# A change to a kernel

A Trainium2 kernel in raw Bass. Each change is traced through the code before it is run; then its result is given, and at the end why.

## The inputs

From the reference program:

~~~python
D_MODEL = 2048
BATCH = 1
SEQ = 512
DEPTH = 1
DEC_BATCH = 8
DEC_SEQ = 4
PAST_LEN = 2048
PAGE_SIZE = 128
N_HEADS = 8
N_KV_HEADS = 4
Q_PER_KV = N_HEADS // N_KV_HEADS
HEAD_DIM = 64
ROT_DIM = HEAD_DIM // 4
ROPE_THETA = 500000.0
Q_BLOCK = 128
ATT_WIDTH = N_HEADS * 2 * HEAD_DIM
KV_WIDTH = N_KV_HEADS * 2 * HEAD_DIM
LRU_WIDTH = 1024
LRU_BLOCKS = 8
LRU_BLOCK_W = LRU_WIDTH // LRU_BLOCKS
CONV_W = 4
LRU_C = 8.0
N_KEYS = 128
N_EXPERTS = N_KEYS * N_KEYS
PEER_HEADS = 8
PEER_TOPK = 16
PEER_KEY_DIM = 256
PEER_HALF = PEER_KEY_DIM // 2
PEER_POS_BLOCK = 128
RMS_EPS = 1e-6
OFF_Q = ATT_WIDTH
OFF_K = OFF_Q + KV_WIDTH
OFF_V = OFF_K + KV_WIDTH
OFF_L = OFF_V + LRU_WIDTH
OFF_GA = OFF_L + D_MODEL
IN_WIDTH = OFF_GA + D_MODEL
kernel_name = 'hybrid_diffattn_rglru_peer_step'
F32 = jnp.float32
~~~

The reference program's inputs, by name, type and shape:

~~~text
x_prompt: float32 [1, 512, 2048]
x_sample: float32 [8, 4, 2048]
cache_k: float32 [1, 160, 128, 4, 128]
cache_v: float32 [1, 160, 128, 4, 128]
state_conv: float32 [1, 8, 3, 1024]
state_h: float32 [1, 8, 1024]
page_table: int32 [8, 16]
norm1_g: float32 [1, 2048]
w_in: float32 [1, 2048, 7168]
lambda_q1: float32 [1, 64]
lambda_k1: float32 [1, 64]
lambda_q2: float32 [1, 64]
lambda_k2: float32 [1, 64]
subln_g: float32 [1, 128]
conv_w: float32 [1, 4, 1024]
conv_b: float32 [1, 1024]
lru_wa: float32 [1, 8, 128, 128]
lru_ba: float32 [1, 1024]
lru_wx: float32 [1, 8, 128, 128]
lru_bx: float32 [1, 1024]
lru_lambda: float32 [1, 1024]
w_att_up: float32 [1, 1024, 2048]
w_lru_up: float32 [1, 1024, 2048]
w_out: float32 [1, 2048, 2048]
norm2_g: float32 [1, 2048]
peer_wq: float32 [1, 2048, 2048]
peer_k1: float32 [1, 128, 128]
peer_k2: float32 [1, 128, 128]
peer_u: float32 [1, 16384, 2048]
peer_v: float32 [1, 16384, 2048]
final_g: float32 [2048]
~~~

## The kernel

This version passes the check below. Parts that the changes do not touch are left out, as marked.

~~~python
from contextlib import ExitStack, contextmanager
import numpy as np
import concourse.bass as bass
from concourse import mybir
F32 = mybir.dt.float32
I32 = mybir.dt.int32
U32 = mybir.dt.uint32
ALU = mybir.AluOpType
ACT = mybir.ActivationFunctionType
AX = mybir.AxisListType
P = 128
D = 2048
DC = D // P
SEQ, NB, NT = 512, 8, 4
TB = SEQ // P
# ... lines 16 to 20 left out
LW, LB = 1024, 8
# ... lines 22 to 24 left out
SLOTS = PH * TOPK
HF = P // 2
EPS = 1e-6
LAM_INIT = 0.8 - 0.6 * float(np.exp(-0.3 * 0))
# ... lines 29 to 31 left out
C_ID, C_CAUSAL, C_NEW, C_COMB, C_CS, C_ISC, C_REP, C_IOTA, C_ONE, C_PAGE, C_SEL, C_TOK = (
    0, 128, 256, 384, 448, 528, 530, 562, 578, 706, 707, 723)
C_END = 727
def shape_constants():
# ... lines 36 to 39 left out
    bb, g, comp, r, t = p // 64, p // 16 % 4, p // 8 % 2, p // 4 % 2, p % 4
    key = np.arange(NS)
    for pair in range(NB // 2):
        seen = (key[None, :] // NT == (2 * pair + bb)[:, None]) & (key[None, :] % NT <= t[:, None])
# ... lines 44 to 62 left out
        self.eng, self.sem, self.base, self.n = eng, sem, 0, 0
    def did(self, ins):
        ins.then_inc(self.sem, 1)
        self.n += 1
        return ins
    def settle(self):
        self.eng.wait_ge(self.sem, self.base + self.n)
# ... lines 70 to 77 left out
def build_trunk(nc, io):
    with ExitStack() as ctx:
        def sem(name):
            return ctx.enter_context(nc.semaphore(name))
# ... lines 82 to 84 left out
        def at(off, words, spec=None, **dims):
            assert off + words <= AREA
            v = area[:, off:off + words]
            return v.rearrange(spec, **dims) if spec else v
        W_AT, X_AT, A_AT, L_AT, M_AT = 0, 16384, 25088, 29440, 33792
        R_AT = M_AT + 8704
        K_AT = AREA - 1500
# ... lines 92 to 96 left out
        const = at(K_AT, C_END)
        ident, causal = const[:, C_ID:C_ID + P], const[:, C_CAUSAL:C_CAUSAL + P]
        ones = const[:, C_ONE:C_ONE + P]
# ... lines 100 to 103 left out
        prmT = small(LB * 40, "p (n c) -> p n c", n=LB)
# ... lines 105 to 107 left out
        lam2 = small(2)
        neglam = small(1)
        csel = small(1)
        sp8 = small(LB)
        rowidx = small(2 * NB).bitcast(I32)
        stats = small(64)
        xs = at(M_AT, 5 * D, "p (b n) -> p b n", b=5)
        junk = at(L_AT, 2 * D, "p (b n) -> p b n", b=2)
        prm = at(44100, LW)
# ... lines 117 to 126 stand in the diff
        steps_g = Steps(nc.gpsimd, sem("pool_steps"))
        held = {e.engine: sem(f"held_{n}") for n, e in enumerate((nc.vector, nc.scalar, nc.gpsimd, nc.tensor, nc.sync))}
        def settle_apart(steps):
            wait_apart(steps.eng, steps.sem, steps.base + steps.n)
        def wait_apart(eng, s, value):
            eng.wait_ge(s, value)
            eng.sem_inc(held[eng.engine], 1)
# ... lines 134 to 138 left out
        w_in = io["w_in"][0].rearrange("(k p) n -> p k n", p=P)
        s_const, s_prm, s_lamq, s_pt = sem("const_in"), sem("prm_in"), sem("lamq_in"), sem("pages_in")
# ... lines 141 to 144 left out
        w_in_sem = [sem(f"w_slot{s}_in") for s in range(4)]
        s_lamw = sem("lam_parts")
        s_lame = sem("lam_exp")
        s_spl = [sem(f"softplus_{k}") for k in range(4)]
        def transposed_norm(k, src, dstT, gcol):
            nbank = 4 * 5
            def squares(act):
                if k == 0:
                    act.wait_ge(s_spl[3], 1)
# ... lines 154 to 172 left out
            def scale(v):
                v.wait_ge(s_sq, 5 * (k + 1))
                v.tensor_scalar(rstd, ssq, 1.0 / D, EPS, ALU.mult, ALU.add).then_inc(s_ms, 1)
# ... lines 176 to 203 left out
        s_wab = [sem(f"lru_w{a}_in") for a in range(2)]
# ... lines 205 to 207 left out
        def load_gates(sp_, a, n):
            for m, name in enumerate(("lru_wa", "lru_wx")):
                sp_.dma_start(wab[:, a, m, :], io[name].rearrange("l n i j -> (l n) i j")[n]).then_inc(s_wab[a], 16)
        squares, evac_scalar, scale, scale_block, evac_vector, turn = transposed_norm(0, xs, xnT, 0)
        xp = io["x_prompt"][0].rearrange("(b p) d -> b p d", p=P)
        xsm = io["x_sample"].rearrange("b t d -> (b t) d")
        with nc.Block() as block:
            @block.sync
            def _(sp_):
                for tb in range(5):
                    sp_.dma_start(xs[:rows(tb), tb, :], xp[tb] if tb < TB else xsm).then_inc(s_x[tb], 16)
                    if tb == 0:
                        sp_.dma_start(const, io["const"]).then_inc(s_const, 16)
                        sp_.dma_start(gains[0:16, :], io["norm1_g"][0].rearrange("(k p) -> k p", p=P)).then_inc(s_prm, 16)
                        sp_.dma_start(gains[16:32, :], io["norm2_g"][0].rearrange("(k p) -> k p", p=P)).then_inc(s_prm, 16)
                        sp_.dma_start(gains[32:33, :], io["subln_g"]).then_inc(s_prm, 16)
# ... lines 224 to 228 left out
            def _(act):
                act.dma_start(prm[0:24, :], io["state_conv"][0].rearrange("b j c -> (b j) c")).then_inc(s_prm, 16)
                act.dma_start(prm[24:32, :], io["state_h"][0]).then_inc(s_prm, 16)
                act.dma_start(prm[32:36, :], io["conv_w"][0]).then_inc(s_prm, 16)
                for r, name in enumerate(("conv_b", "lru_ba", "lru_bx", "lru_lambda")):
                    act.dma_start(prm[36 + r:37 + r, :], io[name]).then_inc(s_prm, 16)
                for r, name in enumerate(("lambda_q1", "lambda_k1", "lambda_q2", "lambda_k2")):
                    act.dma_start(lamq[:, r, :], io[name][0].partition_broadcast(P)).then_inc(s_lamq, 16)
                pages = io["page_table"]
                act.dma_start(pt, pages.rearrange("b g -> (b g)").partition_broadcast(P)).then_inc(s_pt, 16)
                squares(act)
# ... lines 240 to 247 stand in the diff
                scale(v)
                v.wait_ge(s_lamq, 64)
                for a in range(2):
                    ins = v.tensor_tensor_reduce(lamp[:, a, :], lamq[:, 2 * a, :], lamq[:, 2 * a + 1, :], 1.0, 0.0,
                                                 ALU.mult, ALU.add, stats[:, a:a + 1])
# ... lines 253 to 257 left out
                v.wait_ge(s_pT, 1)
                v.tensor_copy(prmT, PS[:, 6, 0:320].rearrange("p (n c) -> p n c", n=LB)).then_inc(s_pTe, 1)
# ... lines 260 to 311 stand in the diff
                pe.wait_ge(s_prm, 16 * 10)
                pe.transpose(PS[:, 7, 0:33], gains[0:33, :], ident[0:33, 0:33]).then_inc(s_gT, 1)
                for n in range(LB):
# ... lines 315 to 320 left out
        xlP = at(44032, LB * 515, "p (n t) -> p n t", n=LB)
        xlS = at(48152, LB * NB * 7, "p (n b j) -> p n b j", n=LB, b=NB)
# ... lines 323 to 329 left out
        hx = at(A_AT + 3248, NB)
        s_xl, s_xle, s_pad = sem("xl_tile"), sem("xl_evac"), sem("conv_rows")
# ... lines 332 to 337 left out
        with nc.Block() as block:
# ... lines 339 to 356 left out
            def _(pe):
# ... lines 358 to 370 left out
                pe.sem_inc(s_qkve, 2)
                pe.sem_inc(s_sig, 1)
                with pe.Fori(0, 4) as i:
                    for a in range(2):
# ... lines 375 to 386 left out
                            pe.matmul(PS[:, 6 + m, :], wab[:, a, m, :], xc[:, a, 0:SEQ], start=True, stop=True)
                            ins = pe.matmul(PS[:, m, 0:NS], wab[:, a, m, :], xc[:, a, SEQ:T], start=True, stop=True)
# ... lines 389 to 394 stand in the diff
                    act.wait_ge(s_xl, 2 * n + 2)
                    act.activation(xlP[:, n, 3 + HALF:515], PS[:, (2 * n + 1) % 4, 0:SEQ - HALF], ACT.Copy)
                    act.activation(xlS[:, n, :, 3:7], b_t(PS[:, (2 * n + 1) % 4, SEQ - HALF:HALF]),
                                   ACT.Copy).then_inc(s_xle, 1)
                def turn2(i, v_part):
                    for a in range(2):
                        for tb in range(5):
# ... lines 402 to 405 left out
                            else:
                                dst = qk[:rows(tb), tb, bass.ds(i * 512 + HC * a, HC)]
# ... lines 408 to 414 left out
                        act.wait_ge(s_la, i * 2 + a + 1)
                        act.activation(av, rg[:, a, :], ACT.Exp)
# ... lines 417 to 427 stand in the diff
                v.wait_ge(s_xle, 16)
                with steps_v.loop(4, 2 * 19) as i:
                    for a in range(2):
                        n = i * 2 + a
                        steps_v.did(v.tensor_copy(pnb[:, a, 0:7].unsqueeze(1), prmT[:, bass.ds(n, 1), 32:39]))
                        steps_v.did(v.tensor_copy(pnb[:, a, 7:8], sp8[:, bass.ds(n, 1)]))
                        steps_v.settle()
                        xs_in = [xlP[:, bass.ds(n, 1), j:j + SEQ] for j in range(CW)]
                        xs_smp = [xlS[:, bass.ds(n, 1), :, j:j + NT].rearrange("p a b t -> p (a b) t") for j in range(CW)]
                        oP, oS = xc[:, a, 0:SEQ].unsqueeze(1), b_t(xc[:, a, SEQ:T])
                        steps_v.did(v.tensor_scalar(oP, xs_in[0], pnb[:, a, 0:1], pnb[:, a, 4:5], ALU.mult, ALU.add))
                        steps_v.did(v.tensor_scalar(oS, xs_smp[0], pnb[:, a, 0:1], pnb[:, a, 4:5], ALU.mult, ALU.add))
                        for j in range(1, CW):
                            steps_v.settle()
                            if j < CW - 1:
                                steps_v.did(v.scalar_tensor_tensor(oP, xs_in[j], pnb[:, a, j:j + 1], oP, ALU.mult, ALU.add))
                                steps_v.did(v.scalar_tensor_tensor(oS, xs_smp[j], pnb[:, a, j:j + 1], oS, ALU.mult, ALU.add))
                            else:
                                v.scalar_tensor_tensor(oP, xs_in[j], pnb[:, a, j:j + 1], oP, ALU.mult, ALU.add)
                                v.scalar_tensor_tensor(oS, xs_smp[j], pnb[:, a, j:j + 1], oS, ALU.mult,
                                                       ALU.add).then_inc(s_xc, 1)
# ... lines 449 to 454 left out
                        v.scalar_tensor_tensor(th, uu, 1.0, th, ALU.add, ALU.mult).then_inc(s_tm, 1)
# ... lines 456 to 481 left out
        with nc.Block() as block:
            @block.vector
            def _(v):
# ... lines 485 to 488 left out
                for tb in range(5):
# ... lines 490 to 501 left out
                    v.tensor_tensor(t2, tmp[:, 2], tmp[:, 3], ALU.add).then_inc(s_rope, 1)
# ... lines 503 to 530 left out
            def _(sp_):
# ... lines 532 to 537 left out
                for tb in range(5):
                    sp_.wait_ge(s_rope, tb + 1)
                    store(sp_, kp[tb] if tb < TB else ks, qk[:rows(tb), tb, 1024:1536])
                sp_.wait_ge(s_lrow, 1)
                store(sp_, io["conv_sample"][0].rearrange("b j c -> (b j) c"), lastrows[0:24, :])
                store(sp_, io["h_sample"][0], lastrows[24:32, :])
                store(sp_, io["conv_prompt"][0, 0], lastrows[32:35, :])
                store(sp_, io["h_prompt"][0], lastrows[35:36, :])
# ... lines 546 to 550 left out
        qbd = at(39008, NB * NG * 64, "p (b g c) -> p b g c", b=NB, g=NG)
        kTn = at(44032, NG * NS, "p (g t) -> p g t", g=NG)
        s_qbd = sem("q_blockdiag")
        s_S, s_nb, s_p, s_dg = sem("scores"), sem("neg_max"), sem("exp"), sem("diagonals")
        s_wt, s_wte, s_pv, s_att = sem("weights_T"), sem("weights_T_sbuf"), sem("values"), sem("att_sbuf")
# ... lines 556 to 564 stand in the diff
                        for r in range(2):
                            col = 16 * g + 8 * c + 4 * r
                            steps_g.settle()
                            steps_g.did(g_.tensor_copy(qbd[64 * c:64 * c + 64, :, g, col:col + 4],
                                           qT[64 * c:64 * c + 64, 2 * g + r, SEQ:T].rearrange("p (b t) -> p b t", b=NB)))
                steps_g.settle()
                g_.tensor_copy(kTn, kT[:, :, SEQ:T]).then_inc(s_qbd, 1)
            @block.tensor
            def _(pe):
                def scores(it):
                    h, qb = its[it]
                    if it >= 3:
# ... lines 577 to 671 left out
        wTs = at(37920, 17 * 64, "p (j c) -> p j c", j=17)
        snew = at(44160, NS)
# ... lines 674 to 683 stand in the diff
                                      sem("sample_values"), sem("sample_att_sbuf"))
        s_vo, s_vt = sem("sample_values_sbuf"), sem("sample_values_T")
        PAIRS = NB // 2
        with nc.Block() as block:
            @block.gpsimd
            def _(g_):
                for pr in range(PAIRS):
# ... lines 691 to 712 stand in the diff
                        pe.wait_ge(s_wA, pr)
                        pe.wait_ge(s_wB, 2 * pr)
                    elif U >= 3:
                        pe.wait_ge((s_evA, s_evB)[(U - 3) % 2], (U - 3) // 2 + 1)
                    for j in range(4):
                        ins = pe.transpose(PS[:, 5 + U % 3, j * P:(j + 1) * P],
                                           kv[:, slot, (qd % 2) * 4 + j, g * P:(g + 1) * P], ident)
                    ins.then_inc(s_T, 1)
                def score(pr, n):
                    bb, u = n // 16, n % 16
# ... lines 723 to 727 left out
                    pe.matmul(PS[64 * bb:64 * bb + 64, qd, :], qbd[:, 2 * pr + bb, g, :], KTs[:, U % 4, :],
                              start=g == 0, stop=g == 3).then_inc(s_sc, 1)
                for pr in range(PAIRS):
# ... lines 731 to 737 left out
                    for bb in range(2):
                        for g in range(NG):
                            ins = pe.matmul(PS[64 * bb:64 * bb + 64, 4, 0:NS], qbd[:, 2 * pr + bb, g, :], kTn[:, g, :],
# ... lines 741 to 752 left out
                    pe.wait_ge(s_wB, 2 * (pr + 1))
                    for bb in range(2):
# ... lines 755 to 766 stand in the diff
                        for bb in range(2):
                            o = 32 * bb + 8 * g
# ... lines 769 to 779 left out
            def _(act):
                def copy(dst, src):
                    return act.activation(dst, src, ACT.Copy)
                for pr in range(PAIRS):
                    take_keys(act, copy, pr, 0, s_evA)
                    act.wait_ge(s_nbs, pr + 1)
                    act.activation(pS[:, 0:PAST].rearrange("p (a k) -> p a k", a=4), PS[:, 0:4, :], ACT.Exp, bias=sst[:, 3:4],
                                   scale=SC, accum_out=sst[:, 4:5])
# ... lines 788 to 845 left out
        with nc.Block() as block:
# ... lines 847 to 902 left out
            def _(v):
                v.sem_inc(s_mA, 4)
                v.sem_inc(s_mB, 4)
# ... lines 906 to 909 left out
                for r in range(2):
                    v.wait_ge(s_aps, 8 * (r + 1))
                    v.tensor_scalar(ars[:, SQW * r:SQW * (r + 1)].rearrange("p (k t) -> p k t", k=8), PS[:, :, 0:HALF],
                                    1.0 / P, EPS, ALU.mult, ALU.add).then_inc(s_ams, 1)
# ... lines 914 to 919 left out
                with steps_v.loop(NCH, 4) as i:
                    for x in range(4):
# ... lines 922 to 926 left out
                        v.tensor_tensor(dst, dst, sgl[:, x, :], ALU.add).then_inc(s_mB, 1)
# ... lines 928 to 930 left out
        def stream_pairs(sp_, src, tile_done, per, upto=NCH):
            with sp_.Fori(1, upto // 2) as i:
                for a in range(2):
                    wait_apart(sp_, tile_done, i * (2 * per) + per * (a - 1))
                    load_w(sp_, a, src[:, :, bass.ds(i * (2 * HC) + HC * a, HC)])
        with nc.Block() as block:
            @block.sync
            def _(sp_):
                for tb in range(5):
                    sp_.dma_start(h[:rows(tb), tb, :], xp[tb] if tb < TB else xsm).then_inc(s_xr, 16)
# ... lines 941 to 956 left out
            def _(v):
                v.sem_inc(s_hadd, 5)
                v.wait_ge(s_xr, 16 * 5)
                with v.Fori(0, NCH // 2) as i:
                    for a in range(2):
                        for tb in range(5):
                            v.wait_ge(s_o, i * 10 + 5 * a + tb + 1)
                            dst = h[:rows(tb), tb, bass.ds(i * (2 * HC) + HC * a, HC)]
                            v.tensor_tensor(dst, dst, PS[:rows(tb), tb, 0:HC], ALU.add).then_inc(s_hadd, 1)
# ... lines 966 to 970 left out
        squares, evac_scalar, scale, scale_block, evac_vector, turn = transposed_norm(1, h, xn2T, 16)
        with nc.Block() as block:
            @block.sync
            def _(sp_):
                for a in range(2):
                    sp_.dma_start(kk[:, a, :], io[f"peer_k{a + 1}"][0]).then_inc(s_kk, 16)
# ... lines 977 to 983 left out
            def _(v):
                scale(v)
# ... lines 986 to 998 left out
                for tb in range(5):
                    turn(pe, tb, xsc[:rows(tb), tb % 2, :])
# ... lines 1001 to 1010 stand in the diff
        idx = at(L_AT + 160, 160, "p (b u k) -> p b u k", b=5, u=2).bitcast(U32)
        idxf = at(L_AT + 320, 160, "p (b u k) -> p b u k", b=5, u=2)
# ... lines 1013 to 1015 left out
        selpf = at(L_AT + 800, 160, "p (a m) -> p a m", a=2)
        pick = at(L_AT + 960, 160, "p (a m) -> p a m", a=2)
# ... lines 1018 to 1020 left out
        eidS = at(L_AT + 1300, P).bitcast(I32)
# ... lines 1022 to 1028 left out
        with nc.Block() as block:
# ... lines 1030 to 1052 left out
            def _(act):
                act.sem_inc(s_qpe, 4)
                with act.Fori(0, NCH // 2) as i:
                    for a in range(2):
# ... lines 1057 to 1061 left out
                        act.activation(gexp, rel, ACT.Exp).then_inc(s_gexp, 1)
            @block.vector
            def _(v):
                did, settle = steps_v.did, lambda: settle_apart(steps_v)
                tiles = [(tb, u) for tb in range(5) for u in range(2)]
                for tb in range(5):
# ... lines 1068 to 1074 stand in the diff
                        did(v.max(vals[:, tb, u, 0:8], key_scores(tb, u)))
                    settle()
                    for tb, u in tiles:
                        did(v.max_index(idx[:, tb, u, 0:8], vals[:, tb, u, 0:8], key_scores(tb, u)))
                    for tb, u in tiles:
                        ins = v.match_replace(S2[:, tb, u, :], vals[:, tb, u, 0:8], key_scores(tb, u), -3e38)
                    ins.then_inc(s_l1, 1)
                    wait_apart(v, s_l1, head + 2)
                    for tb, u in tiles:
                        did(v.max(vals[:, tb, u, 8:16], S2[:, tb, u, :]))
# ... lines 1085 to 1093 stand in the diff
                        did(v.max(best[:, tb, 0:8], cand[:, tb]))
                    settle()
                    for tb in range(5):
                        did(v.max_index(sel[:, tb, 0:8], best[:, tb, 0:8], cand[:, tb]))
                    for tb in range(5):
                        did(v.match_replace(cand2[:, tb], best[:, tb, 0:8], cand[:, tb], -3e38))
                    settle()
                    for tb in range(5):
                        did(v.max(best[:, tb, 8:16], cand2[:, tb]))
                    settle()
                    for tb in range(5):
                        did(v.max_index(sel[:, tb, 8:16], best[:, tb, 8:16], cand2[:, tb]))
                    v.tensor_tensor(rel, best, best[:, :, 0:1].broadcast_to([P, 5, 16]), ALU.subtract).then_inc(s_rel, 1)
                    settle()
                    flat = sel.rearrange("p b k -> p (b k)")
                    did(v.tensor_scalar(selp[:, 0, :], flat, 4, None, ALU.logical_shift_right))
# ... lines 1110 to 1115 stand in the diff
                                            const[:, C_IOTA:C_IOTA + 16].unsqueeze(1).broadcast_to([P, 80, 16]), ALU.is_equal))
                        settle()
                        did(v.tensor_tensor(picked.rearrange("p (b k) i -> p b k i", b=5),
                                            eq.rearrange("p (b k) i -> p b k i", b=5),
                                            idxf[:, :, u, :].unsqueeze(2).broadcast_to([P, 5, 16, 16]), ALU.mult))
                        settle()
                        did(v.tensor_reduce(pick[:, u, :], picked, AX.X, ALU.add))
                    settle()
                    pk = pick.rearrange("p u (b k) -> p u b k", b=5)
                    did(v.scalar_tensor_tensor(eid[:, 0:SEQ].rearrange("p (b m) -> p b m", b=TB)[:, :, bass.ds(head * 16, 16)],
                                               pk[:, 0, 0:TB], float(NK), pk[:, 1, 0:TB], ALU.mult, ALU.add))
                    did(v.scalar_tensor_tensor(eidS[0:NS, bass.ds(head * 16, 16)], pk[0:NS, 0, TB], float(NK),
                                               pk[0:NS, 1, TB], ALU.mult, ALU.add))
                    v.wait_ge(s_gexp, head + 1)
                    did(v.tensor_reduce(gsum, gexp, AX.X, ALU.add))
                    settle()
                    did(v.reciprocal(gsum, gsum))
# ... lines 1133 to 1141 left out
                lo, hi, left, right = slice(0, HF), slice(HF, P), slice(P, P + HF), slice(P + HF, 2 * P)
                for tile, tmp in ((eid, cand[:, 0, 0:HF].bitcast(I32)), (gate, cand2[:, 0, 0:HF])):
# ... lines 1144 to 1149 left out
        RING = 8
        TURNS = SLOTS // RING
        S_TURNS = SLOTS // 4 // RING
        H_TURNS = TURNS // 2
        EARLY = P + HF
        V0 = TURNS + H_TURNS
# ... lines 1156 to 1163 stand in the diff
        ring = [at(s * D, D) for s in range(RING)]
        gfb = at(27968, D)
        Xn = at(30016, D)
        acts = at(32064, T)
        eidx = at(32608, LATE).bitcast(I32)
        Sb = [at(51232, LATE), at(32960, LATE)]
        xnB = at(33312, DC * LATE, "p (k t) -> p k t", k=DC)
# ... lines 1171 to 1173 left out
        stage = at(26624, RING).bitcast(I32)
        stage_e = at(26632, PR).bitcast(I32)
        el = at(26648, PR)
        act8 = at(26664, RING)
# ... lines 1178 to 1180 left out
        products = nc.dram_tensor("late_products", (NX, LATE), F32, kind="Internal").ap()
# ... lines 1182 to 1184 left out
        s_in = [sem(f"row_slot{s}_in") for s in range(RING)]
        s_used, s_staged = sem("rows_used"), sem("rows_staged")
        s_un = [sem(f"u_chunk{s}_in") for s in range(4)]
# ... lines 1188 to 1191 left out
        s_act, s_gelu, s_coef = sem("acts"), sem("gelu"), sem("coefs")
        s_vd, s_root2, s_y, s_sum = sem("block_summed"), sem("y_root"), sem("y_ready"), sem("samples_summed")
        with nc.Block() as block:
            @block.sync
            def _(sp_):
                u_chunks = io["peer_u"][0].rearrange("(c p) n -> p c n", p=P)
                out_chunks = products.rearrange("(c p) t -> p c t", p=P)
                sp_.dma_start(gfb, io["norm2_g"][0].partition_broadcast(P)).then_inc(s_g2, 16)
# ... lines 1200 to 1202 left out
                with sp_.Fori(0, CH // 4 - 1) as i:
                    for a in range(4):
                        wait_apart(sp_, s_ut, i * 16 + (4 * a + 4))
                        sp_.dma_start(Un[:, a:a + 1, :], u_chunks[:, bass.ds(i * 4 + (a + 4), 1), :]).then_inc(s_un[a], 16)
# ... lines 1207 to 1214 left out
                sp_.sem_inc(s_all, 1)
# ... lines 1216 to 1221 left out
            def _(g_):
                g_.sem_inc(s_used, RING)
                def gather(table, turn_no, first):
                    for q in range(RING // 4):
                        wait_apart(g_, s_used, turn_no * RING + (4 * q + 4))
                        g_.tensor_copy(stage[:, 4 * q:4 * q + 4], eid[:, bass.ds(first + 4 * q, 4)]).then_inc(s_staged, 1)
                        wait_apart(g_, s_staged, turn_no * 2 + (q + 1))
                        for s in range(4 * q, 4 * q + 4):
                            g_.indirect_dma_start(ring[s], None, table,
                                                  bass.IndirectOffsetOnAxis(ap=stage[:, s:s + 1], axis=0)
                                                  ).then_inc(s_in[s], 16)
                def gather_products(j):
                    wait_apart(g_, s_elc, j + 1)
                    g_.tensor_copy(stage_e, eidx[:, bass.ds(j * PR, PR)]).then_inc(s_es, 1)
                    wait_apart(g_, s_es, j + 1)
                    for s in range(PR):
                        g_.indirect_dma_start(el[:, s:s + 1], None, one_by_one,
                                              bass.IndirectOffsetOnAxis(ap=stage_e[:, s:s + 1], axis=0)).then_inc(s_el, 16)
# ... lines 1240 to 1256 stand in the diff
                def dots(b):
                    for half in ([slice(0, P)] if b == 0 else [slice(0, HF), slice(HF, P)]):
                        src = half if b == 0 else slice(0, HF)
                        steps_v.did(v.scalar_tensor_tensor(Xn[half], h[src, b, :], rstd[src, b:b + 1], gfb[src],
                                                           ALU.mult, ALU.mult))
                    steps_v.settle()
                    with steps_v.loop(TURNS if b == 0 else H_TURNS, 1) as i:
                        for s in range(RING):
                            v.wait_ge(s_in[s], i * 16 + (16 * TURNS * b + 16))
                            v.tensor_tensor_reduce(ring[s], ring[s], Xn, 1.0, 0.0, ALU.mult, ALU.add,
                                                   act8[:, s:s + 1]).then_inc(s_used, 1)
                        wait_apart(v, s_used, i * RING + (SLOTS * b + 2 * RING))
                        steps_v.did(v.tensor_copy(acts[:, bass.ds(i * RING + SLOTS * b, RING)], act8))
                        settle_apart(steps_v)
                    v.sem_inc(s_act, 1)
# ... lines 1272 to 1276 left out
                def take_products(j):
                    wait_apart(v, s_el, j * (16 * PR) + 16 * PR)
                    v.tensor_copy(acts[:, bass.ds(j * PR + EARLY, PR)], el).then_inc(s_elc, 1)
                    wait_apart(v, s_elc, j + 2)
                def add_half(home, other):
                    steps_v.did(v.tensor_tensor(h[home, 1, :], h[home, 1, :], Xn[home], ALU.add))
                    steps_v.settle()
                    steps_v.did(v.tensor_copy(Xn[home], Xn[other]))
                    steps_v.settle()
                    steps_v.did(v.tensor_tensor(h[home, 1, :], h[home, 1, :], Xn[home], ALU.add))
                    steps_v.settle()
                    steps_v.did(v.memset(Xn, 0.0))
                    steps_v.settle()
                def weigh(dst, first, trips, products_too):
                    with v.Fori(first, first + trips) as i:
                        for s in range(RING):
                            v.wait_ge(s_in[s], i * 16 + (16 * V0 + 16))
                            v.wait_ge(s_used, i * RING + (RING * V0 + s + RING))
# ... lines 1295 to 1301 stand in the diff
                    v.wait_ge(s_root2, b + 1)
                    steps_v.did(v.reciprocal(frs[0:np_, b:b + 1], frs[0:np_, b:b + 1]))
                    steps_v.settle()
                    src = h[:, b, :] if b < TB else PS[0:np_, 0:4, :].rearrange("p a n -> p (a n)")
# ... lines 1306 to 1308 left out
                for k in range(4):
                    ins = v.tensor_scalar(eidx[:, SEG[k + 2].start - EARLY:SEG[k + 2].stop - EARLY], eid[:, SEG[k + 2]],
                                          float(LATE), const[:, C_TOK + k:C_TOK + k + 1], ALU.mult, ALU.add)
# ... lines 1312 to 1315 left out
                steps_v.did(v.memset(Xn, 0.0))
                coefs(0)
# ... lines 1318 to 1328 stand in the diff
                add_half(slice(HF, P), slice(0, HF))
                v.sem_inc(s_vd, 1)
# ... lines 1331 to 1339 stand in the diff
                finish(1)
                weigh(h[:, 3, :], 3 * TURNS, TURNS, False)
                v.sem_inc(s_vd, 1)
                finish(2)
                weigh(Xn, TB * TURNS, S_TURNS, False)
                v.sem_inc(s_vd, 1)
# ... lines 1346 to 1348 left out
            def _(act):
# ... lines 1350 to 1355 left out
                def take_products(turn_no, a):
                    act.wait_ge(s_pr, turn_no * 4 + (a + 3))
                    act.wait_ge(s_st[a % 2], turn_no * 32 + (16 * (a // 2) + 16))
                    act.activation(Sb[a % 2], PS[:, 4 + a % 2, 0:LATE], ACT.Copy).then_inc(s_pre, 1)
# ... lines 1360 to 1364 left out
                def gelu(k):
                    cols = SEG[k]
                    act.wait_ge(s_act, k + 1)
                    act.activation(acts[:, cols], acts[:, cols], ACT.Gelu).then_inc(s_gelu, 1)
                def root(b):
# ... lines 1370 to 1380 left out
                    act.activation(frs[0:np_, b:b + 1], fsq[0:np_, b:b + 1], ACT.Sqrt, bias=eps[0:np_],
                                   scale=1.0 / D).then_inc(s_root2, 1)
                act.activation(xnB, xn2T[:, :, EARLY:T], ACT.Copy).then_inc(s_xnB, 1)
                act.sem_inc(s_pr, 2)
                act.sem_inc(s_pre, 2)
                for a in range(2):
                    act.sem_inc(s_st[a], 16)
# ... lines 1388 to 1394 left out
                act.dma_start(gfb, io["final_g"].partition_broadcast(P)).then_inc(s_gf, 16)
# ... lines 1396 to 1411 left out
            def _(pe):
# ... lines 1413 to 1440 left out
                pe.wait_ge(s_vd, TB + 1)
# ... lines 1442 to 1452 left out
def kernel(**inputs):
# ... lines 1454 to 1456 left out
    arrays, io = {}, {}
    for name in _INS + ['const']:
        a = np.ascontiguousarray(inputs[name]) if name != 'const' else shape_constants()
        arrays[f"in_{name}_dram"] = a
        io[name] = nc.dram_tensor(f"in_{name}_dram", a.shape, mybir.dt.from_np(a.dtype), kind="ExternalInput").ap()
    for name, shape in _OUTS.items():
        io[name] = nc.dram_tensor(f"out_{name}_dram", shape, F32, kind="ExternalOutput").ap()
# ... lines 1464 to 1466 left out
~~~

## The check

Each version is built for the chip and then run in the instruction-level simulator with its race detector on. The run must end, and the outputs must be finite and agree with the reference within bounds. A version can fail by a data race, a semaphore race, a deadlock, NaN or inf, wrong values, a read of memory that it has not written, or a refusal by the build. The simulator fills memory that was never written with NaN and refuses most reads of bytes that still belong to an earlier tile. The race detector takes semaphore waits and drains, with what follows from them, as order. Queue order serves between TensorE's matmuls and transposes, except in the row-tile case below; on another engine it does not order a compute instruction's write after an earlier compute instruction's read, whatever the distance. It also counts as data races, when nothing orders them, two engines on one PSUM bank and 32-partition quadrant, reads included; two matmuls from different row tiles of one tiling mode into one bank and quadrant; and two Pool instructions in which different Q7 cores both read or both write the same 16 partitions, the cores being counted from each operand's start partition. A wait on an engine's compute instruction covers its earlier compute instructions. Most reads of SBUF or PSUM bytes last written under another tensor's name are refused, padding included.

## Change 1, to the kernel above

~~~diff
--- before.py
+++ after.py
@@ -117,10 +117,10 @@
         gains = at(45200, P)
         lamq = at(45400, 4 * HD, "p (a d) -> p a d", a=4)
         lamp = at(45700, 2 * HD, "p (a d) -> p a d", a=2)
-        pt = at(45900, 16 * NB).bitcast(I32)
-        ptm = at(46130, 16 * NB)
-        sp = at(46000, 8 * LB, "p (a n) -> p a n", a=8)
-        ptf = at(46300, 3 * NB, "p (a n) -> p a n", a=3)
+        pt = at(33536, 16 * NB).bitcast(I32)
+        ptm = at(33664, 16 * NB)
+        sp = at(33792, 8 * LB, "p (a n) -> p a n", a=8)
+        ptf = at(33900, 3 * NB, "p (a n) -> p a n", a=3)
         def rows(tb):
             return P if tb < TB else NS
         steps_v = Steps(nc.vector, sem("vector_steps"))
@@ -240,8 +240,6 @@
                 act.wait_ge(s_lamw, 1)
                 act.activation(lam2, stats[:, 0:2], ACT.Exp).then_inc(s_lame, 1)
                 evac_scalar(act)
-                act.wait_ge(s_spl[0], 1)
-                act.activation(sp[:, 1, :], sp[:, 0, :], ACT.Exp, scale=-1.0).then_inc(s_spl[1], 1)
             @block.vector
             def _(v):
                 v.memset(ssq, 1.0).then_inc(s_spl[3], 1)
@@ -260,52 +258,6 @@
                 v.wait_ge(s_pTe, 1)
                 for tb in range(5):
                     evac_vector(v, tb)
-                v.wait_ge(s_lame, 1)
-                steps_v.did(v.tensor_tensor(neglam, lam2[:, 1:2], lam2[:, 0:1], ALU.subtract))
-                steps_v.settle()
-                steps_v.did(v.tensor_scalar(neglam, neglam, -LAM_INIT, None, ALU.add))
-                steps_v.settle()
-                steps_v.did(v.scalar_tensor_tensor(csel, const[:, C_ISC + 1:C_ISC + 2], neglam,
-                                                   const[:, C_ISC:C_ISC + 1], ALU.mult, ALU.add))
-                v.wait_ge(s_pt, 16)
-                steps_v.did(v.tensor_tensor(ptm.rearrange("p (b g) -> p b g", b=NB), pt.rearrange("p (b g) -> p b g", b=NB),
-                                            const[:, C_SEL:C_SEL + 16].unsqueeze(1).broadcast_to([P, NB, 16]), ALU.mult))
-                steps_v.settle()
-                steps_v.did(v.tensor_reduce(ptf[:, 0, :], ptm.rearrange("p (b g) -> p b g", b=NB), AX.X, ALU.add))
-                steps_v.settle()
-                steps_v.did(v.tensor_scalar(ptf[:, 1, :], ptf[:, 0, :], 16.0, const[:, C_PAGE:C_PAGE + 1],
-                                            ALU.mult, ALU.add))
-                steps_v.settle()
-                steps_v.did(v.tensor_scalar(ptf[:, 2, :], ptf[:, 1, :], 1.0, None, ALU.add))
-                steps_v.settle()
-                steps_v.did(v.tensor_copy(rowidx[:, 0:NB], ptf[:, 1, :]))
-                steps_v.did(v.tensor_copy(rowidx[:, NB:2 * NB], ptf[:, 2, :]))
-                lam = prmT[:, :, 39]
-                steps_v.did(v.tensor_scalar(sp[:, 0, :], lam, -1.0, None, ALU.mult))
-                steps_v.settle()
-                v.tensor_tensor(sp[:, 0, :], sp[:, 0, :], lam, ALU.max).then_inc(s_spl[0], 1)
-                steps_v.did(v.tensor_scalar(sp[:, 7, :], lam, -1.0, 0.0, ALU.mult, ALU.max))
-                v.wait_ge(s_spl[1], 1)
-                steps_v.did(v.tensor_scalar(sp[:, 2, :], sp[:, 1, :], 2.0, None, ALU.add))
-                steps_v.settle()
-                steps_v.did(v.reciprocal(sp[:, 2, :], sp[:, 2, :]))
-                steps_v.settle()
-                steps_v.did(v.tensor_tensor(sp[:, 2, :], sp[:, 2, :], sp[:, 1, :], ALU.mult))
-                steps_v.settle()
-                steps_v.did(v.tensor_tensor(sp[:, 3, :], sp[:, 2, :], sp[:, 2, :], ALU.mult))
-                steps_v.settle()
-                steps_v.did(v.tensor_scalar(sp[:, 4, :], sp[:, 3, :], 1.0 / 17, 1.0 / 15, ALU.mult, ALU.add))
-                for k in range(13, 0, -2):
-                    steps_v.settle()
-                    steps_v.did(v.tensor_tensor(sp[:, 4, :], sp[:, 4, :], sp[:, 3, :], ALU.mult))
-                    steps_v.settle()
-                    steps_v.did(v.tensor_scalar(sp[:, 4, :], sp[:, 4, :], 1.0 / k, None, ALU.add))
-                steps_v.settle()
-                steps_v.did(v.scalar_tensor_tensor(sp[:, 5, :], sp[:, 4, :], 2.0, sp[:, 2, :], ALU.mult, ALU.mult))
-                steps_v.settle()
-                steps_v.did(v.tensor_tensor(sp[:, 6, :], sp[:, 5, :], sp[:, 7, :], ALU.add))
-                steps_v.settle()
-                steps_v.did(v.tensor_scalar(sp8, sp[:, 6, :], -8.0, None, ALU.mult))
             @block.tensor
             def _(pe):
                 pe.wait_ge(s_const, 16)
@@ -389,6 +341,8 @@
                         ins.then_inc(s_gate, 1)
             @block.scalar
             def _(act):
+                act.wait_ge(s_spl[0], 1)
+                act.activation(sp[:, 1, :], sp[:, 0, :], ACT.Exp, scale=-1.0).then_inc(s_spl[1], 1)
                 for n in range(LB):
                     act.wait_ge(s_xl, 2 * n + 1)
                     act.activation(xlP[:, n, 3:3 + HALF], PS[:, (2 * n) % 4, 0:HALF], ACT.Copy).then_inc(s_xle, 1)
@@ -417,11 +371,59 @@
                         act.activation(th, rg[:, a, :], ACT.Tanh, scale=-1.0).then_inc(s_ab, 1)
                         act.wait_ge(s_tm, i * 2 + a + 1)
                         act.activation(uu, th, ACT.Sqrt).then_inc(s_sr, 1)
+                act.wait_ge(s_pad, 1)
                 with act.Fori(0, 3) as i:
                     turn2(i, False)
                 turn2(3, True)
             @block.vector
             def _(v):
+                v.wait_ge(s_lame, 1)
+                steps_v.did(v.tensor_tensor(neglam, lam2[:, 1:2], lam2[:, 0:1], ALU.subtract))
+                steps_v.settle()
+                steps_v.did(v.tensor_scalar(neglam, neglam, -LAM_INIT, None, ALU.add))
+                steps_v.settle()
+                steps_v.did(v.scalar_tensor_tensor(csel, const[:, C_ISC + 1:C_ISC + 2], neglam,
+                                                   const[:, C_ISC:C_ISC + 1], ALU.mult, ALU.add))
+                v.wait_ge(s_pt, 16)
+                steps_v.did(v.tensor_tensor(ptm.rearrange("p (b g) -> p b g", b=NB), pt.rearrange("p (b g) -> p b g", b=NB),
+                                            const[:, C_SEL:C_SEL + 16].unsqueeze(1).broadcast_to([P, NB, 16]), ALU.mult))
+                steps_v.settle()
+                steps_v.did(v.tensor_reduce(ptf[:, 0, :], ptm.rearrange("p (b g) -> p b g", b=NB), AX.X, ALU.add))
+                steps_v.settle()
+                steps_v.did(v.tensor_scalar(ptf[:, 1, :], ptf[:, 0, :], 16.0, const[:, C_PAGE:C_PAGE + 1],
+                                            ALU.mult, ALU.add))
+                steps_v.settle()
+                steps_v.did(v.tensor_scalar(ptf[:, 2, :], ptf[:, 1, :], 1.0, None, ALU.add))
+                steps_v.settle()
+                steps_v.did(v.tensor_copy(rowidx[:, 0:NB], ptf[:, 1, :]))
+                steps_v.did(v.tensor_copy(rowidx[:, NB:2 * NB], ptf[:, 2, :]))
+                lam = prmT[:, :, 39]
+                steps_v.did(v.tensor_scalar(sp[:, 0, :], lam, -1.0, None, ALU.mult))
+                steps_v.settle()
+                v.tensor_tensor(sp[:, 0, :], sp[:, 0, :], lam, ALU.max).then_inc(s_spl[0], 1)
+                steps_v.did(v.tensor_scalar(sp[:, 7, :], lam, -1.0, 0.0, ALU.mult, ALU.max))
+                v.wait_ge(s_spl[1], 1)
+                steps_v.did(v.tensor_scalar(sp[:, 2, :], sp[:, 1, :], 2.0, None, ALU.add))
+                steps_v.settle()
+                steps_v.did(v.reciprocal(sp[:, 2, :], sp[:, 2, :]))
+                steps_v.settle()
+                steps_v.did(v.tensor_tensor(sp[:, 2, :], sp[:, 2, :], sp[:, 1, :], ALU.mult))
+                steps_v.settle()
+                steps_v.did(v.tensor_tensor(sp[:, 3, :], sp[:, 2, :], sp[:, 2, :], ALU.mult))
+                steps_v.settle()
+                steps_v.did(v.tensor_scalar(sp[:, 4, :], sp[:, 3, :], 1.0 / 17, 1.0 / 15, ALU.mult, ALU.add))
+                for k in range(13, 0, -2):
+                    steps_v.settle()
+                    steps_v.did(v.tensor_tensor(sp[:, 4, :], sp[:, 4, :], sp[:, 3, :], ALU.mult))
+                    steps_v.settle()
+                    steps_v.did(v.tensor_scalar(sp[:, 4, :], sp[:, 4, :], 1.0 / k, None, ALU.add))
+                steps_v.settle()
+                steps_v.did(v.scalar_tensor_tensor(sp[:, 5, :], sp[:, 4, :], 2.0, sp[:, 2, :], ALU.mult, ALU.mult))
+                steps_v.settle()
+                steps_v.did(v.tensor_tensor(sp[:, 6, :], sp[:, 5, :], sp[:, 7, :], ALU.add))
+                steps_v.settle()
+                steps_v.did(v.tensor_scalar(sp8, sp[:, 6, :], -8.0, None, ALU.mult))
+                steps_v.settle()
                 v.memset(xlP[:, :, 0:3], 0.0)
                 v.tensor_copy(xlS[:, :, :, 0:3], prmT[:, :, 0:24].rearrange("p n (b j) -> p n b j", b=NB)).then_inc(s_pad, 1)
                 v.wait_ge(s_pad, 1)
@@ -556,9 +558,20 @@
         s_mk = sem("masked")
         its = [(h, qb) for h in range(NH) for qb in range(TB)]
         SC = HD ** -0.5
+        cache = [io[n].rearrange("l n (r k) g c -> (l n r) (k g c)", k=8) for n in ("cache_k", "cache_v")]
+        slots = at(W_AT, 16384, "p (s m) -> p s m", s=4)
+        kv = at(W_AT, 16384, "p (s j n) -> p s j n", s=4, j=8)
+        s_cache = [sem(f"cache_slot{s}_in") for s in range(4)]
+        def slot_of(bb, hf):
+            return 3 - 2 * bb - hf
+        def load_cache(g_, what, b, hf, slot):
+            g_.indirect_dma_start(slots[:, slot, :], None, cache[what],
+                                  bass.IndirectOffsetOnAxis(ap=rowidx[:, hf * NB + b:hf * NB + b + 1], axis=0)
+                                  ).then_inc(s_cache[slot], 16)
         with nc.Block() as block:
             @block.gpsimd
             def _(g_):
+                load_cache(g_, 0, 0, 0, slot_of(0, 0))
                 steps_g.did(g_.memset(qbd, 0.0))
                 for c in range(2):
                     for g in range(NG):
@@ -674,10 +687,6 @@
         comb = at(44192, 64)
         sst = at(44256, 16)
         vo = at(44300, 512)
-        cache = [io[n].rearrange("l n (r k) g c -> (l n r) (k g c)", k=8) for n in ("cache_k", "cache_v")]
-        slots = at(W_AT, 16384, "p (s m) -> p s m", s=4)
-        kv = at(W_AT, 16384, "p (s j n) -> p s j n", s=4, j=8)
-        s_cache = [sem(f"cache_slot{s}_in") for s in range(4)]
         s_T, s_evA, s_evB, s_sc = sem("k_transposed"), sem("kT_scalar"), sem("kT_vector"), sem("sample_scores")
         s_new, s_nbs, s_ps, s_c64 = sem("new_scores"), sem("sample_neg_max"), sem("sample_exp"), sem("sample_diag")
         s_w, s_wA, s_wB, s_v, s_pve = (sem("sample_weights_T"), sem("weights_T_scalar"), sem("weights_T_vector"),
@@ -691,22 +700,21 @@
                     for what in range(2):
                         for bb in range(2):
                             for hf in range(2):
-                                b, slot = 2 * pr + bb, 2 * bb + hf
+                                b, slot = 2 * pr + bb, slot_of(bb, hf)
+                                if (pr, what, bb, hf) == (0, 0, 0, 0):
+                                    continue
                                 if what == 0 and pr >= 1:
                                     g_.wait_ge(s_v, 4 * (pr - 1) + 2 * bb + hf + 1)
                                 if what == 1:
                                     g_.wait_ge(s_T, 16 * b + 8 * (hf + 1))
-                                g_.indirect_dma_start(
-                                    slots[:, slot, :], None, cache[what],
-                                    bass.IndirectOffsetOnAxis(ap=rowidx[:, hf * NB + b:hf * NB + b + 1], axis=0)
-                                ).then_inc(s_cache[slot], 16)
+                                load_cache(g_, what, b, hf, slot)
             @block.tensor
             def _(pe):
                 def turn_keys(pr, n):
                     bb, u = n // 16, n % 16
                     qd, g = u // 4, u % 4
                     U = 32 * pr + n
-                    slot = 2 * bb + u // 8
+                    slot = slot_of(bb, u // 8)
                     if u % 8 == 0:
                         pe.wait_ge(s_cache[slot], 16 * (2 * pr + 1))
                     if n < 3 and pr:
@@ -755,12 +763,12 @@
                         dst = PS[32 * bb:32 * bb + 32, 4, :]
                         cols = slice(32 * bb, 32 * bb + 32)
                         for hf in range(2):
-                            pe.wait_ge(s_cache[2 * bb + hf], 16 * (2 * pr + 2))
+                            pe.wait_ge(s_cache[slot_of(bb, hf)], 16 * (2 * pr + 2))
                             if hf == 0:
                                 pe.matmul(dst, wTs[0:NS, 16, cols], vn[0:NS, TB, :], start=True, stop=False)
                             for j in range(8):
                                 ins = pe.matmul(dst, wTs[:, 8 * hf + j, cols],
-                                                kv[:, 2 * bb + hf, j, :], start=False, stop=hf == 1 and j == 7)
+                                                kv[:, slot_of(bb, hf), j, :], start=False, stop=hf == 1 and j == 7)
                             ins.then_inc(s_v, 1)
                     pe.wait_ge(s_vo, pr + 1)
                     for g in range(NG):
@@ -1001,10 +1009,11 @@
         eid = at(26880, T).bitcast(I32)
         gate = at(27424, T)
         R0 = R_AT
+        SUMS = 8 * 16 + 8
         qc = at(R0, 2 * 2 * T, "p (a u t) -> p a u t", a=2, u=2)
         S2 = at(R0 + 2176, 5 * 2 * NK, "p (b u n) -> p b u n", b=5, u=2)
-        cand = at(R0 + 3456, 5 * 256, "p (b m) -> p b m", b=5)
-        cand2 = at(R0 + 4736, 5 * 256, "p (b m) -> p b m", b=5)
+        cand = at(R0 + 3456, 5 * SUMS, "p (b m) -> p b m", b=5)
+        cand2 = at(R0 + 4736, 5 * SUMS, "p (b m) -> p b m", b=5)
         eq = at(R0 + 6016, 5 * 256, "p (m i) -> p m i", i=16)
         picked = at(R0 + 7296, 5 * 256, "p (m i) -> p m i", i=16)
         vals = at(L_AT, 160, "p (b u k) -> p b u k", b=5, u=2)
@@ -1068,7 +1077,7 @@
                     ins = v.memset(key_scores(tb), 0.0)
                 ins.then_inc(s_z4, 1)
                 v.sem_inc(s_l1, 1)
-                per = 5 * 8 + 2 + 5 * 5 + 2 + 1 + 6 + 2 + 4
+                per = 5 * 8 + 3 + 5 * 5 + 2 + 4 + 6 + 2 + 4
                 with steps_v.loop(PH, per) as head:
                     wait_apart(v, s_ks, head + 1)
                     for tb, u in tiles:
@@ -1085,9 +1094,11 @@
                     settle()
                     for tb, u in tiles:
                         did(v.max_index(idx[:, tb, u, 8:16], vals[:, tb, u, 8:16], S2[:, tb, u, :]))
-                    did(v.tensor_tensor(cand.rearrange("p b (i j) -> p b i j", i=16),
-                                        vals[:, :, 0, :].unsqueeze(3).broadcast_to([P, 5, 16, 16]),
-                                        vals[:, :, 1, :].unsqueeze(2).broadcast_to([P, 5, 16, 16]), ALU.add))
+                    did(v.tensor_tensor(cand[:, :, 0:P].rearrange("p b (i j) -> p b i j", i=8),
+                                        vals[:, :, 0, 0:8].unsqueeze(3).broadcast_to([P, 5, 8, 16]),
+                                        vals[:, :, 1, :].unsqueeze(2).broadcast_to([P, 5, 8, 16]), ALU.add))
+                    did(v.tensor_tensor(cand[:, :, P:SUMS], vals[:, :, 0, 8:16],
+                                        vals[:, :, 1, 0:1].broadcast_to([P, 5, 8]), ALU.add))
                     settle()
                     did(v.tensor_copy(idxf, idx))
                     for tb in range(5):
@@ -1110,6 +1121,11 @@
                     did(v.tensor_scalar(selp[:, 1, :], flat, 15, None, ALU.bitwise_and))
                     settle()
                     did(v.tensor_copy(selpf, selp))
+                    settle()
+                    did(v.scalar_tensor_tensor(pick[:, 0, :], selpf[:, 0, :], 8.0, selpf[:, 1, :], ALU.is_ge, ALU.mult))
+                    settle()
+                    did(v.tensor_tensor(selpf[:, 0, :], selpf[:, 0, :], pick[:, 0, :], ALU.add))
+                    did(v.tensor_tensor(selpf[:, 1, :], selpf[:, 1, :], pick[:, 0, :], ALU.subtract))
                     for u in range(2):
                         settle()
                         did(v.tensor_tensor(eq, selpf[:, u, :].unsqueeze(2).broadcast_to([P, 80, 16]),
@@ -1156,8 +1172,8 @@
         LATE = T - EARLY
         PR = 16
         LATE_V = TURNS + H_TURNS
-        PR_ALONE = HF // PR
-        PR_BESIDE = (LATE - HF) // PR
+        N_PR = LATE // PR
+        PR_V = LATE_V - HF // PR
         SEG = [slice(0, P), slice(P, P + HF), slice(P + HF, 2 * P), slice(2 * P, 3 * P), slice(3 * P, SEQ), slice(SEQ, T)]
         NX = NK * NK
         CH = NX // P
@@ -1240,17 +1256,15 @@
                 u_rows, v_rows = io["peer_u"][0], io["peer_v"][0]
                 with g_.Fori(0, V0) as i:
                     gather(u_rows, i, i * RING)
-                with g_.Fori(0, LATE_V) as i:
+                with g_.Fori(0, PR_V) as i:
                     gather(v_rows, i + V0, i * RING)
                 g_.sem_inc(s_elc, 1)
                 g_.wait_ge(s_eidx, 1)
                 g_.wait_ge(s_all, 1)
-                with g_.Fori(0, PR_ALONE) as i:
+                with g_.Fori(0, N_PR) as i:
+                    gather(v_rows, i + (V0 + PR_V), (i + PR_V) * RING)
                     gather_products(i)
-                with g_.Fori(0, PR_BESIDE) as i:
-                    gather(v_rows, i + (V0 + LATE_V), (i + LATE_V) * RING)
-                    gather_products(i + PR_ALONE)
-                with g_.Fori(LATE_V + PR_BESIDE, TB * TURNS + S_TURNS) as i:
+                with g_.Fori(PR_V + N_PR, TB * TURNS + S_TURNS) as i:
                     gather(v_rows, i + V0, i * RING)
             @block.vector
             def _(v):
@@ -1295,7 +1309,7 @@
                             v.scalar_tensor_tensor(dst, ring[s], acts[:, bass.ds(i * RING + s, 1)], dst, ALU.mult,
                                                    ALU.add).then_inc(s_used, 1)
                         if products_too:
-                            take_products(i - (LATE_V - PR_ALONE))
+                            take_products(i - PR_V)
                     v.wait_ge(s_used, RING * (V0 + first + trips + 1))
                 def finish(b):
                     np_ = rows(b)
@@ -1318,11 +1332,10 @@
                 weigh(h[:, 0, :], 0, TURNS, False)
                 v.sem_inc(s_vd, 1)
                 coefs(1)
-                weigh(Xn, TURNS, H_TURNS, False)
+                weigh(Xn, TURNS, PR_V - TURNS, False)
+                weigh(Xn, PR_V, LATE_V - PR_V, True)
+                v.sem_inc(s_act, 1)
                 add_half(slice(0, HF), slice(HF, P))
-                with v.Fori(0, PR_ALONE) as j:
-                    take_products(j)
-                v.sem_inc(s_act, 1)
                 coefs(2)
                 weigh(Xn, LATE_V, H_TURNS, True)
                 v.sem_inc(s_act, 1)
@@ -1331,9 +1344,9 @@
                 coefs(3)
                 v.wait_ge(s_gf, 16)
                 finish(0)
-                weigh(h[:, 2, :], 2 * TURNS, PR_BESIDE - H_TURNS, True)
+                weigh(h[:, 2, :], 2 * TURNS, PR_V + N_PR - 2 * TURNS, True)
                 v.sem_inc(s_act, 2)
-                weigh(h[:, 2, :], 2 * TURNS + PR_BESIDE - H_TURNS, TURNS + H_TURNS - PR_BESIDE, False)
+                weigh(h[:, 2, :], PR_V + N_PR, 3 * TURNS - PR_V - N_PR, False)
                 v.sem_inc(s_vd, 1)
                 coefs(4)
                 coefs(5)
~~~

### Trace

1. The hunks, in order.
 - Scratch `pt`, `ptm`, `sp`, `ptf` move from 45900 and up to 33536..33924.
 - The exp of `sp[:, 0, :]` and the Vector chain (lambda, page rows, softplus) leave block 1 and open block 2, with an added `steps_v.settle()` before the `xlP` memset and an added `act.wait_ge(s_pad, 1)` before `turn2`.
 - `cache`, `slots`, `kv`, `s_cache` are defined earlier. One `load_cache` is issued in the prompt attention block, and `slot_of` reverses the slots.
 - `cand`, `cand2` shrink from 256 to `SUMS` = 136 sums; the index decode gains three instructions; `per` changes.
 - The product gathers pair with value turns from turn 20 (`PR_V`, `N_PR`).

2. Addresses of the moved scratch. `junk` = 29440 + 4096, so it ends at 33536. `pt` is 33536..33664, `ptm` 33664..33792, `sp` 33792..33856, `ptf` 33900..33924. `xs` starts at M_AT = 33792. Does `sp` or `ptf` destroy `xs`? Their first writes are now in block 2, while `xs` feeds the norm of block 1. Only `pt` is written in block 1, by DMA, and it touches neither `junk` nor `xs`. In block 2 the chain cannot stay at 45900, because `xlP` covers 44032..48152; the move fits that.

3. Who else writes 33536..33924 in block 2? The placement of `qk` is left out; `qk` lying from M_AT would put `turn2`'s writes over `sp` and `ptf`. `turn2` now follows `act.wait_ge(s_pad, 1)`, and `s_pad` is raised by the Vector copy issued after the added `settle()`, which covers every counted read of `sp`, `ptf` and `ptm`. The one uncounted instruction, the `max`, is covered by later waits on the same engine. The tenants of 33536..33792 in block 2 are also left out. A Vector write there inside the trip loop would come after the settle. No printed line conflicts.

4. Can block 2 lock at its start? ACT waits `s_spl[0]`. Vector reaches that increment after `s_lame` (ACT, block 1) and `s_pt` (DMA of block 1). Then ACT's exp raises `s_spl[1]`, which Vector awaits before the rational part. PE waits on ACT's evacuations, and ACT waits on nothing from PE before the exp. ACT's later `s_pad` wait depends on Vector work that needs only that exp. No cycle.

5. Readers of the results. `sp8` is read in the trip loop by `pnb[:, a, 7:8]`; the settle precedes it. `lam = prmT[:, :, 39]` was written in block 1 under `s_pTe`. `rowidx` is read by the indirect DMAs in a later block. Beyond the moved chain itself, `csel` and `neglam` have no printed reader in block 2. The in-place `sp` sequence keeps its settles, and the exp reads `sp[:, 0, :]` after the `max` that raises `s_spl[0]`.

6. Early cache load. `slot_of(0, 0)` = 3, so it writes words 12288..16384 during prompt attention. Does that block keep anything there? Its buffers are in omitted lines; the printed ones are `qbd` 39008..41056 and `kTn` 44032..44160. The reversal gives (0,0)→3, (0,1)→2, (1,0)→1, (1,1)→0, so the early load takes the top quarter only. Nothing printed overlaps it; the omitted buffers cannot be settled.

7. Slot counts. Pair 0 skips only (0,0,0,0), so slot 3 still receives 2 loads per pair. PE waits `s_cache[slot]` ≥ 16·(2pr+1) for keys and 16·(2pr+2) for values: 16 and 32 at pr 0, 112 and 128 at pr 3. The value load into slot 3 waits `s_T` ≥ 16b+8, the first eight `turn_keys` groups of b, which are the ones reading `slot_of(bb, 0)`. Keys of the next pair wait `s_v` ≥ 4(pr-1)+2bb+hf+1, raised in bb, hf order by matmuls now reading `kv[:, slot_of(bb, hf), j, :]`. All printed uses were renamed alike.

8. Candidate pruning. With both lists sorted downwards, pair (i, j) is dominated by (i+1)(j+1)-1 others; for i ≥ 8 and j ≥ 1 that is at least 17. So the top 16 lie in i < 8 with any j, plus i = 8..15 with j = 0. That is 128 + 8 = 136. Columns 128..135 hold `vals0[8+e] + vals1[0]`.

9. Decode. Column 16i+j below 128 gives sel>>4 = i < 8 and sel&15 = j; `is_ge` 8 yields 0 and nothing changes. Column 128+e gives 8 and e; `pick` = e, so the pair becomes 8+e and 0. Column 135 gives 15 and 0. Correct at both ends. Shapes: `[P, 5, 8, 16]` for both broadcasts, `[P, 5, 8]` for the tail. Three free dims were already in use.

10. Hazards there. `selpf` is settled before `pick` is written; `pick` is settled before the two in-place ops; each `u` pass begins with a settle, and `tensor_reduce` overwrites `pick[:, 0, :]` only after that. `vals[..., 8:16]` is settled before `cand`. The old `pick` of the previous head was read by counted ops with later settles. Count: one more for the tail and three more for the decode. `per` goes from 82 to 40+3+25+2+4+6+2+4 = 86, a rise of 4. It agrees. The later `cand[:, 0, 0:HF]` needs 64 of 136.

11. Peer numbers: TURNS 16, H_TURNS 8, S_TURNS 4, EARLY 192, LATE 352, V0 24, LATE_V 24, N_PR 22, PR_V 20. Pool: u turns 0..23, v turns 24..43 (i 0..19), then 44..65 with products 0..21, then i 42..83 as turns 66..107. Vector: value turns 0..15, 16..19, 20..23 with j 0..3, 24..31 with j 4..11, 32..41 with j 12..21, 42..47, 48..63, 64.. in the third block's `3 * TURNS` = 48 start, then 64.
 Correction: `weigh(h[:, 3, :], 3 * TURNS, TURNS, False)` covers 48..63, and the samples start at `TB * TURNS`. TB = 512/128 = 4, so that is 64..67 and Pool ends at 68, as `TB * TURNS + S_TURNS` says. Both sides match.

12. Segments. Product j fills `acts` from 192+16j: j 0..3 → 192..255, SEG[2]; j 4..11 → 256..383, SEG[3]; j 12..21 → 384..543, SEG[4] and SEG[5]. The `s_act` increments (1, 1, 2) follow exactly those. Values 20..23 use columns 160..191, finished by `coefs(1)`.

13. Does Pool's wait for `s_all` now starve Vector into a cycle? Vector stalls at value turn 20 instead of 24. Between those points the former code raised only `s_used` and step counts, with no `s_act` or `s_vd`, so nothing feeding `s_all` can lose a signal. Trip i: Pool's gather needs `s_used` from the previous turn, and its products need `s_elc` ≥ i+1, from `take_products(i-1)`. Vector needs the rows, then `s_el` ≥ 256(i+1). It advances at i = 0, 10 and 21.

14. Reuse of `el` and `stage_e` goes through `s_elc`, reuse of `stage` and the ring through `s_in` then `s_used`. The Trainium skill's DMA page says only the full increment of 16 means landed; `s_el` is awaited at all 16·16 per trip, with the next trip's DMAs held by `s_elc`, so no increments mix. `add_half` after the `sem_inc` touches `h` and `Xn`, while the gelu it releases touches `acts`.

15. Forecast. No fault follows from the printed lines. The riskiest new access is the scratch at 33792 beneath block 2's `turn2` output, closed by `act.wait_ge(s_pad, 1)` behind the added `steps_v.settle()`. What remains open is an omitted tenant of slot 3 during prompt attention, or of 33536..33792 in block 2, which could be a data race. A pass is expected.

Verdict before the run: it passes the check (chance of passing: 82 in 100).

### Result

The version failed with a data race.

~~~text
RaceCondition: Serialization hazard (Pool instruction with Q7 core 4 reading SBUF partitions 64-79 then Pool instruction with Q7 core 0 reading SBUF partitions 64-79): the earlier instruction completes at semaphore $172 >= 16 and engine Pool has only waited for $172 >= 0 when the current instruction issues; two Q7 cores both reading, or both writing, the same 16 SBUF partitions at the same time can corrupt data and hang the Pool engine (seen on trn2 hardware). Make the Pool engine wait for the earlier instruction's completion before it issues the current one.
Earlier instruction:
I-1811 :  PL DMACopy out=[dt.float32@area_set+12288:[[53100, 128], [1, 4096]]] in=[dt.float32@in_cache_k_dram_set:[[4096, 2560], [1, 4096]], dt.int32@area_set+52702:[[53100, 128], [1, 1]], R[Pool_last_index_1809]] queue=qPoolDynamic mode=Copy oob_is_err=True cce_op=AluOpType.bypass single_packet=False ant_dge_precooked=False  update:S[cache_slot3_in]+=16
Current instruction:
I-1830 :  PL TensorCopy wait:S[pool_steps]>=9 out=[dt.float32@area_set+3437416:[[53100, 64], [256, 8], [1, 4]]] in=[dt.float32@area_set+3398912:[[53100, 64], [1, 32]]]  update:S[pool_steps]++1
~~~

## Trying a fix

The earlier instruction is the added `load_cache`: slot 3 (word 12288), index `rowidx` on 128 partitions, so core 4 reads partitions 64-79. The current one writes word 39016 from partition 64, `qbd` plus column 8: the copy for c=1, g=0, r=0. Cores count from its start partition, so core 0 reads 64-79. Its `pool_steps` wait of 9 counts the memset and eight c=0 copies, not the DMA; `cache_slot3_in` has been waited for only to 0. Putting `load_cache` before these copies set it off; all eight c=1 copies are exposed. They must be separated from the DMA. Issued after the `kTn` copy, it follows the settle covering them, and `kTn` starts at partition 0. Waiting for slot 3 instead would hold `qbd` behind the transfer. The other printed cache loads come in a later block.

~~~diff
--- before.py
+++ after.py
@@ -572,5 +572,4 @@
             @block.gpsimd
             def _(g_):
-                load_cache(g_, 0, 0, 0, slot_of(0, 0))
                 steps_g.did(g_.memset(qbd, 0.0))
                 for c in range(2):
@@ -583,4 +582,5 @@
                 steps_g.settle()
                 g_.tensor_copy(kTn, kT[:, :, SEQ:T]).then_inc(s_qbd, 1)
+                load_cache(g_, 0, 0, 0, slot_of(0, 0))
             @block.tensor
             def _(pe):
~~~

The last settle covers every copy from partition 64 before the DMA issues, and the `kTn` copy maps cores to partitions as the DMA does. The load stays in the prompt attention block, with slot 3 still receiving two loads per pair, so no count moves. The main risk is a left-out attention buffer in words 12288..16384, or a later fault in the scratch move or product gathers that this stop hid. A pass is likely. Chance of passing: 82 in 100.

The patched version passed the check.

The run confirms that the fault is gone and no second one hid behind it in the simulator; the patched version was not run on a chip. The patch cures the fault by order alone: no wait is added, and the load stays in the prompt attention block. It gives up the load's overlap with the `qbd` memset and the sixteen copies. No other printed place needs mending.

## Why change 1 failed

The rule comes from the check: two Pool instructions in which different Q7 cores both read, or both write, the same 16 partitions race when nothing orders them, the cores being counted from each operand's start partition. The indirect DMA here counts through its index operand, as the message shows. Before the change every cache load was issued in a later block, behind the settle that covers the copies. The hazard is real on trn2, so a chip is at risk too.

The trace in hindsight. Step 6 visited the right line and asked only one question of it: whether words 12288..16384 overlap another buffer. The load was treated as a DMA write into slot 3. Step 5 named the read of `rowidx` only as one in a later block, and it was never set against its Pool neighbours. Apart from that count through the index operand, the text printed before the run held what was needed: the check's clause on Pool instructions, the copies at `64 * c:64 * c + 64`, and a `settle()` that waits on `pool_steps` alone.

Step 15's "No fault follows from the printed lines" is false: it repeated the omission and named the `turn2` scratch as the riskiest access. The open risks left there, an unseen tenant of slot 3 or of 33536..33792 in block 2, are not what failed; the patched version loads the same slot in the same block, only later, and keeps the scratch where it is.

Step 11 first muddled the 48 and 64 starts and gave Pool's last trips as "i 42..83 as turns 66..107", which is false. Its correction, with the end at 68, makes them i 42..67 and turns 66..91. The other counts of steps 10 to 12 hold.

To carry over. When a Pool instruction, an indirect DMA included, is moved among other Pool work, compare which partitions each Q7 core reads, and which it writes, with those of its neighbours on both sides. Count the cores from each operand's start partition, and an indirect DMA's reads through its index operand, here on 128 partitions. Where different cores both read or both write the same 16 partitions, the earlier instruction must be known complete before the later one issues, by semaphore waits or drains, or by order that follows from them; a wait on a count that leaves a DMA out, as `pool_steps` does here, does not cover that DMA unless its completion follows from what raised the count.
